# Low halves of five gate weight units per layer built by a ScalarE negated copy and a GpSimd accumulating DMA

A Trainium2 kernel in raw Bass, reviewed for correctness before it was run.

## The reference

~~~python
import math
import jax, jax.numpy as jnp
from jax import lax
import numpy as np
D_MODEL = 1024
BATCH = 1
SEQ = 256
DEPTH = 2
N_HEADS = 8
QK_NOPE_DIM = 64
QK_ROPE_DIM = 32
V_HEAD_DIM = 64
Q_LORA_RANK = 384
KV_LORA_RANK = 256
ROPE_THETA = 10000.0
Q_BLOCK = 128
CONV_CHANNELS = 512
CONV_WIDTH = 31
POOL_WINDOWS = (2, 4, 8, 16)
POOL_GROUPS = 4
POOL_CHANNELS = 512
POOL_GROUP_DIM = POOL_CHANNELS // POOL_GROUPS
N_BRANCHES = 3
D_FF = -(-8 * D_MODEL // (3 * 256)) * 256
EPS = 1e-6
IN_WIDTHS = (Q_LORA_RANK, KV_LORA_RANK, QK_ROPE_DIM, 2 * CONV_CHANNELS, POOL_CHANNELS, N_BRANCHES * D_MODEL)
D_IN = sum(IN_WIDTHS)
kernel_name = "hybrid_mla_conformer_pool_gated_block"
def rms_norm(x, g):
    x32 = x.astype(jnp.float32)
    y = x32 * lax.rsqrt(jnp.mean(x32 * x32, axis=-1, keepdims=True) + EPS)
    return (y * g.astype(jnp.float32)).astype(x.dtype)
def layer_norm(x, g, b):
    x32 = x.astype(jnp.float32)
    mu = jnp.mean(x32, axis=-1, keepdims=True)
    xc = x32 - mu
    y = xc * lax.rsqrt(jnp.mean(xc * xc, axis=-1, keepdims=True) + EPS)
    return (y * g.astype(jnp.float32) + b.astype(jnp.float32)).astype(x.dtype)
def rope_tables(positions):
    inv_freq = ROPE_THETA ** (-jnp.arange(0, QK_ROPE_DIM, 2, dtype=jnp.float32) / QK_ROPE_DIM)
    ang = positions.astype(jnp.float32)[..., None] * inv_freq
    return jnp.cos(ang), jnp.sin(ang)
def apply_rope(x, cos, sin):
    x32 = x.astype(jnp.float32)
    half = x32.shape[-1] // 2
    x1, x2 = x32[..., :half], x32[..., half:]
    out = jnp.concatenate([x1 * cos - x2 * sin, x2 * cos + x1 * sin], axis=-1)
    return out.astype(x.dtype)
def mla_branch(c_q, c_kv, k_rope_raw, cos, sin, q_norm, w_uq, kv_norm, w_uk, w_uv, w_o):
    B, S, _ = c_q.shape
    q = (rms_norm(c_q, q_norm) @ w_uq).reshape(B, S, N_HEADS, QK_NOPE_DIM + QK_ROPE_DIM)
    q_nope = q[..., :QK_NOPE_DIM]
    q_rope = apply_rope(q[..., QK_NOPE_DIM:], cos[:, :, None, :], sin[:, :, None, :])
    c_kv_n = rms_norm(c_kv, kv_norm)
    k_nope = (c_kv_n @ w_uk).reshape(B, S, N_HEADS, QK_NOPE_DIM)
    v = (c_kv_n @ w_uv).reshape(B, S, N_HEADS, V_HEAD_DIM)
    k_rope = apply_rope(k_rope_raw, cos, sin)
    nb = S // Q_BLOCK
    qn_blocks = q_nope.reshape(B, nb, Q_BLOCK, N_HEADS, QK_NOPE_DIM).transpose(1, 0, 2, 3, 4)
    qr_blocks = q_rope.reshape(B, nb, Q_BLOCK, N_HEADS, QK_ROPE_DIM).transpose(1, 0, 2, 3, 4)
    starts = jnp.arange(nb, dtype=jnp.int32) * Q_BLOCK
    key_idx = jnp.arange(S, dtype=jnp.int32)
    scale = 1.0 / math.sqrt(QK_NOPE_DIM + QK_ROPE_DIM)
    def attend(args):
        qn, qr, start = args
        s = jnp.einsum('bqhd,bkhd->bhqk', qn, k_nope) + jnp.einsum('bqhr,bkr->bhqk', qr, k_rope)
        s = s.astype(jnp.float32) * scale
        q_idx = start + jnp.arange(Q_BLOCK, dtype=jnp.int32)
        causal = key_idx[None, :] <= q_idx[:, None]
        s = jnp.where(causal[None, None], s, -jnp.inf)
        p = jax.nn.softmax(s, axis=-1).astype(v.dtype)
        return jnp.einsum('bhqk,bkhd->bqhd', p, v)
    o = lax.map(attend, (qn_blocks, qr_blocks, starts))
    o = o.transpose(1, 0, 2, 3, 4).reshape(B, S, N_HEADS * V_HEAD_DIM)
    return o @ w_o
def conv_branch(u, conv_w, conv_b, ln_g, ln_b, w_out):
    a, g = jnp.split(u, 2, axis=-1)
    h = a * jax.nn.sigmoid(g)
    h = lax.conv_general_dilated(h, conv_w[:, None, :], window_strides=(1,),
                                 padding=[(CONV_WIDTH - 1, 0)],
                                 dimension_numbers=('NWC', 'WIO', 'NWC'),
                                 feature_group_count=CONV_CHANNELS) + conv_b
    h = jax.nn.silu(layer_norm(h, ln_g, ln_b))
    return h @ w_out
def pool_branch(u, pool_w, pool_scale, w_out):
    B, S, _ = u.shape
    u32 = u.astype(jnp.float32).reshape(B, S, POOL_GROUPS, POOL_GROUP_DIM)
    cs = jnp.cumsum(u32, axis=1)
    t = jnp.arange(S, dtype=jnp.int32)
    outs = []
    for gi, w in enumerate(POOL_WINDOWS):
        c = cs[:, :, gi]
        lag = jnp.pad(c, ((0, 0), (w, 0), (0, 0)))[:, :S]
        count = jnp.minimum(t + 1, w).astype(jnp.float32)[None, :, None]
        outs.append((c - lag) / count)
    pooled = jnp.stack(outs, axis=2)
    d = (pooled - u32).astype(u.dtype)
    m = jnp.einsum('bsgc,gcd->bsgd', d, pool_w).reshape(B, S, POOL_CHANNELS) * pool_scale
    return m @ w_out
def mixer_sublayer(x, cos, sin, norm_pre, w_in, q_norm, w_uq, kv_norm, w_uk, w_uv, w_attn_o,
                   conv_w, conv_b, conv_ln_g, conv_ln_b, w_conv_o, pool_w, pool_scale, w_pool_o,
                   w_mix_o, norm_post):
    B, S, D = x.shape
    h = rms_norm(x, norm_pre)
    z = h @ w_in
    split_at = [int(v) for v in np.cumsum(IN_WIDTHS)[:-1]]
    c_q, c_kv, k_r, u_conv, u_pool, gate_logits = jnp.split(z, split_at, axis=-1)
    y_attn = mla_branch(c_q, c_kv, k_r, cos, sin, q_norm, w_uq, kv_norm, w_uk, w_uv, w_attn_o)
    y_conv = conv_branch(u_conv, conv_w, conv_b, conv_ln_g, conv_ln_b, w_conv_o)
    y_pool = pool_branch(u_pool, pool_w, pool_scale, w_pool_o)
    gates = jax.nn.sigmoid(gate_logits.astype(jnp.float32)).astype(x.dtype).reshape(B, S, N_BRANCHES, D)
    merged = gates[:, :, 0] * y_attn + gates[:, :, 1] * y_conv + gates[:, :, 2] * y_pool
    return rms_norm(merged @ w_mix_o, norm_post)
def ffn_sublayer(x, norm_pre, w_gate, w_up, w_down, norm_post):
    h = rms_norm(x, norm_pre)
    y = (jax.nn.silu(h @ w_gate) * (h @ w_up)) @ w_down
    return rms_norm(y, norm_post)
def setup_inputs(seed: int = 0) -> dict:
    key = jax.random.key(seed)
    ks = jax.random.split(key, 32)
    L, D = DEPTH, D_MODEL
    def dense(k, shape, fan_in):
        return jax.random.normal(k, shape, jnp.float32) * fan_in ** -0.5
    def gain(k, shape):
        return 1.0 + 0.02 * jax.random.normal(k, shape, jnp.float32)
    x = jax.random.normal(ks[0], (BATCH, SEQ, D), jnp.float32)
    offsets = jax.random.randint(ks[1], (BATCH, 1), 0, 4096, dtype=jnp.int32)
    positions = offsets + jnp.arange(SEQ, dtype=jnp.int32)[None, :]
    return {
        "x": x,
        "positions": positions,
        "mix_norm_pre": gain(ks[2], (L, D)),
        "w_in": dense(ks[3], (L, D, D_IN), D),
        "q_norm": gain(ks[4], (L, Q_LORA_RANK)),
        "w_uq": dense(ks[5], (L, Q_LORA_RANK, N_HEADS * (QK_NOPE_DIM + QK_ROPE_DIM)), Q_LORA_RANK),
        "kv_norm": gain(ks[6], (L, KV_LORA_RANK)),
        "w_uk": dense(ks[7], (L, KV_LORA_RANK, N_HEADS * QK_NOPE_DIM), KV_LORA_RANK),
        "w_uv": dense(ks[8], (L, KV_LORA_RANK, N_HEADS * V_HEAD_DIM), KV_LORA_RANK),
        "w_attn_o": dense(ks[9], (L, N_HEADS * V_HEAD_DIM, D), N_HEADS * V_HEAD_DIM),
        "conv_w": dense(ks[10], (L, CONV_WIDTH, CONV_CHANNELS), CONV_WIDTH),
        "conv_b": 0.02 * jax.random.normal(ks[11], (L, CONV_CHANNELS), jnp.float32),
        "conv_ln_g": gain(ks[12], (L, CONV_CHANNELS)),
        "conv_ln_b": 0.02 * jax.random.normal(ks[13], (L, CONV_CHANNELS), jnp.float32),
        "w_conv_o": dense(ks[14], (L, CONV_CHANNELS, D), CONV_CHANNELS),
        "pool_w": dense(ks[15], (L, POOL_GROUPS, POOL_GROUP_DIM, POOL_GROUP_DIM), POOL_GROUP_DIM),
        "pool_scale": 1.0 + 0.1 * jax.random.normal(ks[16], (L, POOL_CHANNELS), jnp.float32),
        "w_pool_o": dense(ks[17], (L, POOL_CHANNELS, D), POOL_CHANNELS),
        "w_mix_o": dense(ks[18], (L, D, D), D),
        "mix_norm_post": gain(ks[19], (L, D)),
        "ffn_norm_pre": gain(ks[20], (L, D)),
        "w_gate": dense(ks[21], (L, D, D_FF), D),
        "w_up": dense(ks[22], (L, D, D_FF), D),
        "w_down": dense(ks[23], (L, D_FF, D), D_FF),
        "ffn_norm_post": gain(ks[24], (L, D)),
    }
def reference(x, positions, mix_norm_pre, w_in, q_norm, w_uq, kv_norm, w_uk, w_uv, w_attn_o,
              conv_w, conv_b, conv_ln_g, conv_ln_b, w_conv_o, pool_w, pool_scale, w_pool_o,
              w_mix_o, mix_norm_post, ffn_norm_pre, w_gate, w_up, w_down, ffn_norm_post):
    cos, sin = rope_tables(positions)
    h = x
    for l in range(DEPTH):
        h = h + mixer_sublayer(h, cos, sin, mix_norm_pre[l], w_in[l], q_norm[l], w_uq[l], kv_norm[l],
                               w_uk[l], w_uv[l], w_attn_o[l], conv_w[l], conv_b[l], conv_ln_g[l],
                               conv_ln_b[l], w_conv_o[l], pool_w[l], pool_scale[l], w_pool_o[l],
                               w_mix_o[l], mix_norm_post[l])
        h = h + ffn_sublayer(h, ffn_norm_pre[l], w_gate[l], w_up[l], w_down[l], ffn_norm_post[l])
    return h
_drawn_inputs = setup_inputs
def setup_inputs(seed=0):
    import zlib
    import numpy as np
    out = dict(_drawn_inputs(seed))
    spreads = {}
    factors = {'q_norm': 8.0,
     'kv_norm': 8.0,
     'conv_ln_g': 12.088,
     'conv_ln_b': 21.094,
     'ffn_norm_post': 3.576,
     'pool_scale': 3.719}
    for name, (base, spread) in spreads.items():
        noise = np.random.default_rng([zlib.crc32(name.encode()), seed]).standard_normal(out[name].shape)
        drawn = base * np.exp(spread * noise) if base else spread * noise
        out[name] = __import__('jax').numpy.asarray(drawn.astype(out[name].dtype))
    for name, factor in factors.items():
        out[name] = (out[name] * factor).astype(out[name].dtype)
    return out
~~~

## The kernel before

This version passed the check below.

Parts that the change does not touch are left out, as marked.

~~~python
from contextlib import ExitStack
import concourse.bass as bass
import numpy as np
from concourse import mybir
F32 = mybir.dt.float32
F32R = mybir.dt.float32r
I32 = mybir.dt.int32
ALU = mybir.AluOpType
ACT = mybir.ActivationFunctionType
AX_X = mybir.AxisListType.X
P = 128
LAYERS, SEQ, D = 2, 256, 1024
TOK = SEQ // P
KD = D // P
HEADS, NOPE, ROPE, VDIM = 8, 64, 32, 64
QK = NOPE + ROPE
HR = ROPE // 2
Q_RANK, KV_RANK = 384, 256
CONV, TAPS = 512, 31
CT = CONV // P
POOL_WINDOWS = (2, 4, 8, 16)
D_FF = 2816
FT = D_FF // P
EPS = 1e-6
MASKED = -2.0 ** 127
LARGEST = 3.4028234e38
TWO_PI = 6.283185307179586
PI_BELOW = 3.1415925
ROUND = 12582912.0
TURN = (6.28125, 0.0019350051879882812, 3.01991598196e-07)
WU = 1024
RING = 5
(U_G, U_A, U_CQ, U_CKV, U_Q, U_POOL, U_K, U_V, U_GATE, U_POOLO, U_ATTNO, U_CONVO, U_MIX, U_FFN,
 U_LAST, U_DOWN, UNITS) = (0, 4, 8, 12, 16, 19, 23, 24, 25, 49, 53, 57, 61, 69, 109, 113, 135)
CKV_W = KV_RANK + ROPE
FULL_CHUNKS = 5
LAST_W = D_FF - 512 * FULL_CHUNKS
CHUNKS = FULL_CHUNKS + 1
BLK = 32
QUADS = P // BLK
HEAD_MOVES = QUADS * (QK // BLK)
POOL_LO = {(l, u) for l in range(LAYERS) for u in (U_FFN, U_FFN + 1)}
POOL_LO |= {(l, u) for l in range(1, LAYERS) for u in (0, 1)}
def on_pool(g):
    return (g // UNITS, g % UNITS) in POOL_LO
def lo_count(g):
    return sum(on_pool(i) == on_pool(g) for i in range(g + 1))
PAIR = (("G", "CQ", "Q", "K", "GATE0", "GATE2", "GATE4", "POOLO", "ATTNO", "CONVO", "MIX",
         "F0", "F1", "F2", "F3", "F4", "FL", "DOWN"),
        ("A", "CKV", "POOL", "V", "GATE1", "GATE3", "GATE5", "POOLO", "ATTNO", "CONVO", "MIX",
         "F0", "F1", "F2", "F3", "F4", "DOWN"))
WIDE = ("MIX", "DOWN")
WARM = 13
LAST_UNIT = (
    {"G": 3, "CQ": 11, "Q": 18, "K": 23, "GATE0": 28, "GATE2": 36, "GATE4": 44, "POOLO": 50, "ATTNO": 54,
     "CONVO": 58, "MIX": 68, "F0": 72, "F1": 80, "F2": 88, "F3": 96, "F4": 104, "FL": 112, "DOWN": 134},
    {"A": 7, "CKV": 15, "POOL": 22, "V": 24, "GATE1": 32, "GATE3": 40, "GATE5": 48, "POOLO": 52, "ATTNO": 56,
     "CONVO": 60, "F0": 76, "F1": 84, "F2": 92, "F3": 100, "F4": 108})
FULL = (len(PAIR[0]), len(PAIR[1]) - len(WIDE))
FREED = tuple(len(uses) - len(WIDE) for uses in PAIR)
def freed(pair, use):
    before = PAIR[pair][:PAIR[pair].index(use)]
    return len([u for u in before if u not in WIDE])
def fulls(pair, use):
    upto = PAIR[pair][:PAIR[pair].index(use) + 1]
    return len([u for u in upto if pair == 0 or u not in WIDE])
TP = (["X0", "X1", "X2", "X3", "HC0", "HC1", "CQ0", "CQ1",
       "MT0", "MT1", "P0", "P1", "P2", "P3", "P4", "V0", "P5", "P6", "P7", "V1",
      "M0", "M1", "M2", "M3", "F0", "F1", "F2", "F3"])
TPN = {name: n for n, name in enumerate(TP)}
T_USES = len(TP)
HI_OF = [n for n in TP if n[:2] != "HC" and n[0] != "P"]
MUL_OF = [n for n in TP if n[0] in "XF"]
TP_FULL = T_USES // 2
TP_GIVEN = 2
M_Q, M_D, M_STAT = 0, 1, 2
M_USES = 3
R_X, R_CQ, R_CKV, R_MIX, R_F, R_DOWN, NSTAT = 0, 2, 4, 6, 8, 10, 12
STAT_WIDTH = [D, D, Q_RANK, Q_RANK, KV_RANK, KV_RANK, D, D, D, D, D, D]
C_PRE, C_PREF, C_QN, C_KVN, C_PS, C_CB, C_LG, C_LB, C_CW, NPAR = 0, 8, 16, 19, 21, 25, 29, 33, 37, 161
K_ID, K_FREQ, K_ONE, K_MASK, K_BAND, NCONST = 0, 128, 144, 272, 528, 2064
BANDW = SEQ + P
H_CQ, H_CKV, H_O, H_POOL, H_CONV = 0, 3, 5, 9, 13
STEPS = HEADS // 2 * TOK
TAP_ORDER = [(c, k) for k in range(TAPS) for c in range(CT)]
GATES = 24
V_AFTER = (14, 22)
# ... lines 88 to 92 left out
MT_AFTER, MEAN_AFTER = 2, 22
# ... lines 94 to 102 left out
def build(nc, W, pool_w, par_d, const_d, gain_d, x_d, xc_d, pos_d, out_d):
    with ExitStack() as ctx:
        def sb(name, shape, dt=F32):
            return ctx.enter_context(nc.sbuf_tensor(name, shape, dt))
        def sem(name):
            return ctx.enter_context(nc.semaphore(name))
        raw = sb("raw", [P, RING, WU])
        w_hi = sb("w_hi", [P, RING, WU], F32R)
        w_lo = sb("w_lo", [P, RING, WU], F32R)
# ... lines 112 to 118 left out
        const = sb("const", [P, NCONST])
        par = sb("par", [P, LAYERS, NPAR])
        sg = sb("sg", [P, TOK, 512])
        u_hc = sb("u_hc", [P, 2, TOK, 512])
# ... lines 123 to 132 left out
        pos_f = sb("pos_f", [P, TOK])
        ssq = sb("ssq", [P, LAYERS * NSTAT])
        mean2 = sb("mean2", [P, LAYERS * NSTAT])
        rstd_all = sb("rstd", [P, LAYERS * NSTAT])
        cvar = sb("cvar", [P, TOK])
        crstd = sb("crstd", [P, TOK])
        half = sb("half", [P, 1])
        minus = sb("minus", [P, 1])
        rhalf = sb("rhalf", [P, LAYERS * TOK])
        nmx = sb("nmx", [P, 2, 2])
        rsum = sb("rsum", [P, 2, 2])
# ... lines 144 to 155 left out
        placed_q = [qk_flat[:, 512 * i:512 * (i + 1)] for i in range(QUADS - 1)] + [gates[:, 1, 512:1024]]
        turned_r, placed_r = u_sb[:, 0, :], u_sb[:, 1, :]
        rope_a, rope_b = hc[:, 0, :], hc[:, 1, :]
        xc = hc[:, :, :].rearrange("p t n -> p (t n)").rearrange("p (c n) -> p c n", c=CT)
        sq = sg[:, :, :].rearrange("p t n -> p (t n)").rearrange("p (c n) -> p c n", c=CT)
        hid = u_sb
        x_cols = gates[:, :, 2 * D - KD:3 * D]
        turned, placed = (gates[:, i, 0:D].rearrange("p (q t k j) -> p q t k j", q=QUADS, t=TOK, k=4)
                          for i in range(2))
        cq = gates[:, :, D:D + Q_RANK + CKV_W]
        csum, cprod = (u_sb[:, i, :].rearrange("p (a n) -> p a n", a=2) for i in range(2))
        ident = const[:, K_ID:K_ID + P]
        ones = const[:, K_ONE:K_ONE + P]
        mask = const[:, K_MASK:K_MASK + SEQ]
        acc = ctx.enter_context(nc.psum_tensor("acc", [P, 4, 512], F32))
        tp = ctx.enter_context(nc.psum_tensor("tp", [P, 2, 512], F32))
        misc = ctx.enter_context(nc.psum_tensor("misc", [P, 2, 512], F32))
        raw_in = [sem(f"raw_in{s}") for s in range(RING)]
        first_in = sem("first_in")
        first_hi = sem("first_hi")
        first_lo = sem("first_lo")
        hi_done = sem("hi_done")
        lo_done = sem("lo_done")
        pool_lo = sem("pool_lo")
        unit_used = sem("unit_used")
        full = [sem(f"full{b}") for b in range(2)]
        free = [sem(f"free{b}") for b in range(4)]
        tp_full = [sem(f"tp_full{b}") for b in range(2)]
        tp_free = [sem(f"tp_free{b}") for b in range(2)]
        tp_hi = sem("tp_hi")
        mul_done = sem("mul_done")
        misc_full = [sem(f"misc_full{b}") for b in range(2)]
        misc_free = [sem(f"misc_free{b}") for b in range(2)]
        const_in = sem("const_in")
        late_in = sem("late_in")
        x_in = [sem(f"x_in{t}") for t in range(TOK)]
        xc_in = [[sem(f"xc_in{t}{h}") for h in range(2)] for t in range(TOK)]
        par_in = sem("par_in")
        pos_in = sem("pos_in")
        zeros_set = sem("zeros_set")
        setup = sem("setup")
        ang_ready = sem("ang_ready")
        tables = sem("tables")
        half_set = sem("half_set")
        rhalf_done = sem("rhalf_done")
        x_ready = [sem(f"x_ready{t}") for t in range(TOK)]
        ssq_done = sem("ssq_done")
        r_done = sem("r_done")
        mean_done = sem("mean_done")
# ... lines 205 to 239 left out
        csilu = sem("csilu")
        conv_hi = sem("conv_hi")
        conv_lo = sem("conv_lo")
        s_done = sem("s_done")
        max_done = sem("max_done")
        exp_done = sem("exp_done")
        inv_done = sem("inv_done")
        shared_out = sem("shared_out")
        summed = sem("summed")
        merged = sem("merged")
        stored = sem("stored")
        between_r = nc.dram_tensor("between_r", (QUADS, P, TOK * KV_RANK // QUADS), F32, kind="Internal").ap()
        block = ctx.enter_context(nc.Block())
        def tokens(t):
            return slice(t * P, (t + 1) * P)
        def probs(n, i):
            hp, t = n // 2, n % 2
            at = 768 * (hp % 2) + 2 * P * t + i * (t + 1) * P
            return qk_flat[:, at:at + (t + 1) * P]
        def split3(ap, a):
            return ap.rearrange("p (a b) -> p a b", a=a)
        def f(ap):
            return ap.bitcast(F32)
        def lo_ready(eng, g):
            eng.wait_ge(pool_lo if on_pool(g) else lo_done, lo_count(g))
        def acc_full(eng, l, b, use):
            pair, t = b // 2, b % 2
            if use in WIDE:
                pair, t = 0, b // 2
            if t == 0:
                eng.wait_ge(full[pair], l * FULL[pair] + fulls(pair, use))
            else:
                eng.wait_ge(unit_used, l * UNITS + LAST_UNIT[pair][use] + 1)
        def acc_freed(eng, l, b, use):
            eng.wait_ge(free[b], l * FREED[b // 2] + freed(b // 2, use) + 1)
        def tp_filled(eng, l, n):
            eng.wait_ge(tp_full[n % 2], l * TP_FULL + n // 2 + 1 - TP_GIVEN)
        def tp_emptied(eng, l, n):
            eng.wait_ge(tp_free[n % 2], l * (T_USES // 2) + n // 2 + 1)
        def hid_tiles(j):
            return slice(4 * j, min(4 * j + 4, FT))
        def placed_for(j, t):
            k = hid_tiles(j)
            return placed[:, :, t, 0:k.stop - k.start, :].rearrange("p q k j -> p k q j")
        def hid_part(dst, j, t):
            return dst[:, hid_tiles(j), tokens(t)].rearrange("p k (q j) -> p k q j", q=QUADS)
        def move_keys(eng, l, part):
            for h in range(2):
                eng.wait_ge(misc_full[h], l * 2 + 1)
            for i in range(HEAD_MOVES // 2 * part, HEAD_MOVES // 2 * (part + 1)):
                c, q = divmod(i, QUADS)
                eng.wait_ge(k_turned, l * (QK // BLK) + c + 1)
                eng.dma_start(u_hc[BLK * c:BLK * (c + 1), q // 2, q % 2, :], turned_k[c][BLK * q:BLK * (q + 1), :]
                              ).then_inc(k_in[part], 16)
        def r_blocks(buf):
# ... lines 295 to 297 left out
        def r_part(dst, t):
            return dst[:, H_CKV:H_CKV + KV_RANK // P, tokens(t)].rearrange("p k (q j) -> p k q j", q=QUADS)
        def hi_stored(eng, l, n):
            eng.wait_ge(tp_hi, l * len(HI_OF) + HI_OF.index(TP[n]) + 1)
        def misc_emptied(eng, l, b, use):
            eng.wait_ge(misc_free[b], l * M_USES + use + 1)
        def stat_ready(eng, l, n):
            eng.wait_ge(r_done, l * NSTAT + n + 1)
        def given_x(name):
            t, h = divmod(int(name[1:]), 2)
# ... lines 308 to 311 left out
        def _(sp):
# ... lines 313 to 318 left out
            def load(l, u, width):
                g = l * UNITS + u
                if g >= RING:
                    lo_ready(sp, g - RING)
                sp.dma_start(raw[:, g % RING, 0:width], W[g * P:(g + 1) * P, 0:width]
                             ).then_inc(raw_in[g % RING], 16)
            def load_gain(l, n):
                if l or n:
# ... lines 327 to 376 left out
            for t in range(TOK):
                for h in range(2):
                    sp.wait_ge(x_ready[t], 4 * (LAYERS - 1) + 3 + h)
                    k = slice(512 * h, 512 * (h + 1))
                    sp.dma_start(out_d[t * P:(t + 1) * P, k], x[:, t, k]).then_inc(stored, 16)
            sp.wait_ge(stored, 16 * 2 * TOK)
        @block.tensor
        def _(pe):
# ... lines 385 to 388 left out
            XT, HT = (xT_hi, xT_lo), (hT_hi, hT_lo)
# ... lines 390 to 401 left out
            for l in range(LAYERS):
# ... lines 403 to 456 left out
                def first_group(u0, name, use, then):
# ... lines 458 to 467 left out
                    def high(i, t):
                        if i < 4 and i % 2 == 0:
                            pe.wait_ge(tp_hi, hi0 + 2 * t + i // 2)
                        if t == 0:
                            pe.wait_ge(hi_done, base + u0 + i + 1)
                        return products(i, t, xT_hi, w_hi)
                    def low_x(i, t, last):
# ... lines 475 to 481 left out
                    for t in range(TOK):
                        bank_free(t, use)
                        if given and t == 0:
# ... lines 485 to 488 left out
                            products(0, 0, xT_hi, w_lo, tiles=(0,))
                            pe.wait_ge(hi_done, base + u0 + 1)
                            products(0, 0, xT_hi, w_hi, tiles=(1,))
                            low_x(0, 0, False)
# ... lines 493 to 715 left out
                    col_group(U_FFN + 8 * j, 4, 2, 512, 0, f"F{j}", XT)
                    col_group(U_FFN + 8 * j + 4, 4, 2, 512, 1, f"F{j}", XT)
                col_group(U_LAST, 4, 2, 2 * LAST_W, 0, "FL", XT)
                def down_waits(i, t):
                    if i % 4 == 0:
                        pe.wait_ge(hid_lo, TOK * (l * CHUNKS + i // 4) + t + 1)
                wide_group(U_DOWN, FT, "DOWN", HT, down_waits,
                           (lambda: x_transposes(l + 1, "X", 0)) if l + 1 < LAYERS else None)
        @block.scalar
        def _(act):
            act.dma_start(raw[:, 0, :], W[0:P, :]).then_inc(first_in, 16)
            act.preload_act_table(ACT.Sigmoid)
            for l in range(LAYERS):
                base = l * UNITS
                def hi(u):
                    g = base + u
                    s, width = g % RING, unit_width(u)
                    act.wait_ge(raw_in[s], 16 * (g // RING + (s > 0)))
                    if g >= RING:
                        act.wait_ge(unit_used, g - RING + 1)
                    for first, end, col in unit_scales(u) or [(0, width, None)]:
                        by = 1.0 if col is None else par[:, l, col:col + 1]
                        ins = act.activation(w_hi[:, s, first:end], raw[:, s, first:end], ACT.Copy, scale=by)
                    ins.then_inc(hi_done, 1)
                def his(first, last):
                    for u in range(first, last):
                        hi(u)
                def bank(b, use):
                    acc_full(act, l, b, use)
                def stat(n):
                    stat_ready(act, l, n)
                    return rstd(l, n)
                def square(n, src, scale=1.0, at=None):
                    i = (l if at is None else at) * NSTAT + n
                    if i:
                        act.wait_ge(ssq_done, i)
                    act.activation(junk[:, 0:src.shape[-1]], src, ACT.Square, scale=scale,
                                   accum_out=ssq[:, i:i + 1]).then_inc(ssq_done, 1)
                def hi_scaled(name, dst):
                    act.wait_ge(mul_done, l * len(MUL_OF) + MUL_OF.index(name) + 1)
                    w = dst.shape[1] * dst.shape[2]
                    src = given_x(name) if l == 0 and name[0] == "X" else tp[:, TPN[name] % 2, 0:w]
                    act.activation(dst, split3(src, dst.shape[1]), ACT.Copy).then_inc(tp_hi, 1)
                def hi_T(name, dst, by=1.0):
                    n = TPN[name]
                    tp_filled(act, l, n)
                    w = dst.shape[1] * dst.shape[2]
                    act.activation(dst, split3(tp[0:dst.shape[0], n % 2, 0:w], dst.shape[1]), ACT.Copy, scale=by
                                   ).then_inc(tp_hi, 1)
                def wide_square(at, n, t, use):
# ... lines 766 to 782 left out
                if l == 0:
                    def hi_first(h):
                        c = slice(512 * h, 512 * (h + 1))
                        act.wait_ge(first_in, 16)
                        act.activation(w_hi[:, 0, c], raw[:, 0, c], ACT.Copy).then_inc((first_hi, hi_done)[h], 1)
                    hi_first(0)
                    hi_scaled("X0", xT_hi[:, 0:4, tokens(0)])
# ... lines 790 to 802 left out
                bank(0, "G")
                act.activation(sg[:, 0, :], acc[:, 0, :], ACT.Sigmoid, scale=stat(R_X)).then_inc(free[0], 1)
                his(6, 8)
                bank(1, "G")
                act.activation(sg[:, 1, :], acc[:, 1, :], ACT.Sigmoid, scale=stat(R_X + 1)).then_inc(free[1], 1)
                act.preload_act_table(ACT.Tanh if l else ACT.Sin)
                his(8, 12)
                if l == 0:
                    act.wait_ge(pad_zero, 1)
                for t in range(TOK):
                    n = TPN["HC0"] + t
                    tp_filled(act, l, n)
                    act.activation(hcT[:, :, TAPS - 1 + t * P:TAPS - 1 + (t + 1) * P],
                                   split3(tp[:, n % 2, :], CT), ACT.Copy).then_inc(tp_free[n % 2], 1)
                his(12, 16)
                for t in range(TOK):
                    bank(t, "CQ")
                    act.activation(cq[:, t, 0:Q_RANK], acc[:, t, 0:Q_RANK], ACT.Copy,
                                   scale=rstd(l, R_X + t)).then_inc(free[t], 1)
                if l == 0:
                    act.wait_ge(par_in, 16)
# ... lines 824 to 830 left out
                for t in range(TOK):
                    bank(2 + t, "CKV")
                    act.activation(cq[:, t, Q_RANK:Q_RANK + CKV_W], acc[:, 2 + t, 0:CKV_W], ACT.Copy,
                                   scale=rstd(l, R_X + t)).then_inc(free[2 + t], 1)
                his(20, 22)
                for t in range(TOK):
# ... lines 837 to 847 left out
                for half_ in range(2):
                    for t in range(TOK):
                        bank(t, "Q")
                        src, done = ((acc, free), (misc, misc_free))[half_]
                        act.activation(q_sb[:, t, 384 * half_:384 * (half_ + 1)], src[:, t, 0:384], ACT.Copy,
                                       scale=stat(R_CQ + t)).then_inc(done[t], 1)
                act.wait_ge(r_in, 16 * QUADS * (l + 1))
                for t in range(TOK):
                    act.activation(r_part(hT_hi, t), r_placed(t), ACT.Copy).then_inc(r_hi, 1)
                his(23, 26)
                act.wait_ge(r_lo, TOK * (l + 1))
                for t in range(TOK):
                    bank(2 + t, "POOL")
                    act.activation(u_sb[:, t, :], acc[:, 2 + t, :], ACT.Copy,
                                   scale=rstd(l, R_X + t)).then_inc(free[2 + t], 1)
                def store_q(q):
                    act.wait_ge(q_in, 16 * HEAD_MOVES * (l + 1))
                    src = placed_q[q][0:QK, :].rearrange("p (t h j) -> p t h j", t=TOK, h=HEADS)
                    act.activation(q_t[0:QK, :, :, q * BLK:(q + 1) * BLK], src, ACT.Copy).then_inc(q_stored, 1)
                his(26, 27)
                for t in range(TOK):
                    bank(t, "K")
                    act.activation(k_sb[:, t, :].rearrange("p (h d) -> p h d", h=HEADS)[:, :, 0:NOPE],
                                   acc[:, t, :].rearrange("p (h d) -> p h d", h=HEADS), ACT.Copy,
                                   scale=stat(R_CKV + t)).then_inc(k_nope, 1)
                    act.wait_ge(k_nope, l * TOK + (t + 1))
                    act.sem_inc(free[t], 1)
                for h in range(2):
                    act.wait_ge(misc_full[h], l * 2 + 1)
                    act.activation(pooled[:, 2 * h:2 * h + 2, :], split3(misc[:, h, :], 2),
                                   ACT.Copy).then_inc(misc_free[h], 1)
                his(27, 28)
                for t in range(TOK):
                    bank(2 + t, "V")
                    act.activation(v_sb[:, t, :], acc[:, 2 + t, :], ACT.Copy,
                                   scale=rstd(l, R_CKV + t)).then_inc(free[2 + t], 1)
                his(28, 29)
                def conv_square():
                    act.wait_ge(centred, l + 1)
                    act.activation(sq[:, :, :], xc, ACT.Square).then_inc(sq_done, 1)
                def conv_silu():
# ... lines 889 to 892 left out
                    act.wait_ge(csilu, l * CT + CT)
                    act.activation(hT_hi[:, H_CONV:H_CONV + CT, :], sq[:, :, :], ACT.Copy).then_inc(conv_hi, 1)
                def share_out(n):
                    act.wait_ge(inv_done, l * STEPS + (n + 1))
# ... lines 897 to 900 left out
                def store_p(m):
# ... lines 902 to 906 left out
                    act.activation(pT[:, hp % 2, :, t * P:t * P + keys], split3(tp[:, n % 2, 0:2 * keys], 2),
                                   ACT.Copy).then_inc(tp_free[n % 2], 1)
                def exponentials(n):
                    keys = (n % 2 + 1) * P
# ... lines 911 to 959 left out
                def hi_hidden(j):
                    act.wait_ge(place_in, 16 * QUADS * QUADS * (l * CHUNKS + j + 1))
                    for t in range(TOK):
                        act.activation(hid_part(hT_hi, j, t), placed_for(j, t), ACT.Copy).then_inc(hid_hi, 1)
                his(74, 77)
                for t in range(TOK):
                    bank(t, "F0")
                    act.activation(sg[:, t, :], acc[:, t, :], ACT.Silu, scale=stat(R_F + t)
                                   ).then_inc(free[t], 1)
                his(77, 81)
                for j in range(1, FULL_CHUNKS):
                    his(U_FFN + 8 * j + 4, U_FFN + 8 * j + 8)
                    for t in range(TOK):
                        bank(t, f"F{j}")
                        acc_freed(act, l, 2 + t, f"F{j - 1}")
                        act.activation(sg[:, t, :], acc[:, t, :], ACT.Silu, scale=rstd(l, R_F + t)
                                       ).then_inc(free[t], 1)
                    his(U_FFN + 8 * j + 8, U_FFN + 8 * j + 10)
# ... lines 978 to 980 left out
                for t in range(TOK):
                    bank(t, "FL")
                    acc_freed(act, l, 2 + t, "F4")
                    act.activation(sg[:, t, 0:LAST_W], acc[:, t, 0:LAST_W], ACT.Silu, scale=rstd(l, R_F + t)
                                   ).then_inc(last_silu, 1)
                act.preload_act_table(ACT.Sigmoid)
# ... lines 987 to 990 left out
                his(128, 135)
            wide_square(LAYERS - 1, R_DOWN, 0, "DOWN")
            i = LAYERS * NSTAT - 1
            act.wait_ge(half_full, 1)
            act.wait_ge(ssq_done, i)
            act.activation(junk[:, 0:512], acc[:, 2, :], ACT.Square, scale=D ** -0.5,
                           accum_out=end_sq[:, 0:1]).then_inc(half_sq, 1)
            act.wait_ge(half_sq, 1)
            acc_full(act, LAYERS - 1, 2, "DOWN")
            act.activation(junk[:, 0:512], acc[:, 3, :], ACT.Square, scale=D ** -0.5,
                           accum_out=ssq[:, i:i + 1]).then_inc(ssq_done, 1)
        @block.vector
        def _(dve):
            dve.memset(diag[:, :], 0.0).then_inc(zeros_set, 1)
            dve.memset(hcT[:, :, 0:TAPS - 1], 0.0).then_inc(pad_zero, 1)
            def post_norm(l, t, which):
                n = (R_MIX, R_DOWN)[which] + t
                at = l * 8 + which * 4 + 2 * t
                dve.wait_ge(gain_in, 16 * (2 * l + which + 1))
                for h in range(2):
                    if at == 8 * LAYERS - 2 and h == 0:
                        dve.wait_ge(half_sq, 1)
                    else:
                        dve.wait_ge(ssq_done, l * NSTAT + n + 1)
                    k = slice(512 * h, 512 * (h + 1))
                    dve.tensor_tensor(acc[:, 2 * t + h, :], acc[:, 2 * t + h, :], gain[:, k], ALU.mult
                                      ).then_inc(yg_done, 1)
                stat_ready(dve, l, n)
                for h in range(2):
                    k = slice(512 * h, 512 * (h + 1))
                    dve.wait_ge(yg_done, at + h + 1)
                    dve.scalar_tensor_tensor(out=x[:, t, k], in0=acc[:, 2 * t + h, :], scalar=rstd(l, n),
                                             in1=x[:, t, k], op0=ALU.mult, op1=ALU.add).then_inc(x_ready[t], 1)
            for l in range(LAYERS):
                base = l * UNITS
                def lo(u):
                    g = base + u
                    if on_pool(g):
                        return
                    s, width = g % RING, unit_width(u)
                    dve.wait_ge(hi_done, g + 1)
                    for first, end, col in unit_scales(u) or []:
                        ins = dve.scalar_tensor_tensor(
                            out=w_lo[:, s, first:end], in0=raw[:, s, first:end], scalar=par[:, l, col:col + 1],
                            in1=f(w_hi[:, s, first:end]), op0=ALU.mult, op1=ALU.subtract)
                    if not unit_scales(u):
                        ins = dve.tensor_tensor(w_lo[:, s, 0:width], raw[:, s, 0:width], f(w_hi[:, s, 0:width]),
                                                ALU.subtract)
                    ins.then_inc(lo_done, 1)
                def los(first, last):
                    for u in range(first, last):
                        lo(u)
                def scaled(name, tiles, width, col):
                    n = TPN[name]
                    if l == 0 and name[0] == "X":
                        t, h = divmod(int(name[1:]), 2)
                        dve.wait_ge(xc_in[t][h], 16)
                        g, v = x_cols[:, 0, 4 * h:4 * h + 4], given_x(name)
                    else:
                        tp_filled(dve, l, n)
                        g, v = par[:, l, col:col + tiles], tp[:, n % 2, 0:tiles * width]
                    g = g.unsqueeze(2).to_broadcast((P, tiles, width))
# ... lines 1053 to 1071 left out
                def rope(dst, src):
# ... lines 1073 to 1083 left out
                    if n < HEADS:
                        a, b = (v.to_broadcast((P, TOK, HEADS, ROPE)) for v in (a, b))
                    return dve.tensor_tensor(dst, a, b, ALU.add)
                tapped = [0]
                def taps(count):
# ... lines 1089 to 1108 left out
                else:
# ... lines 1110 to 1112 left out
                    def lo_first(h):
                        c = slice(512 * h, 512 * (h + 1))
                        dve.wait_ge((first_hi, hi_done)[h], 1)
                        dve.tensor_tensor(w_lo[:, 0, c], raw[:, 0, c], f(w_hi[:, 0, c]), ALU.subtract
                                          ).then_inc((first_lo, lo_done)[h], 1)
                    scaled("X0", 4, P, C_PRE)
                    scaled("X1", 4, P, C_PRE + 4)
# ... lines 1120 to 1209 left out
                def conv_var():
                    dve.wait_ge(misc_full[1], l * 2 + 2)
                    dve.tensor_scalar(cvar[:, :], misc[:, 1, 0:TOK], EPS, None, ALU.add).then_inc(var_in, 1)
                    dve.wait_ge(cstd, l + 1)
                    for t in range(TOK):
# ... lines 1215 to 1261 left out
                def merge(h):
                    for t in range(TOK):
# ... lines 1264 to 1266 left out
                        dve.tensor_tensor(gates[:, t, 512 * h:512 * (h + 1)], g,
                                          gates[:, t, 2 * D + 512 * h:2 * D + 512 * (h + 1)],
                                          ALU.add).then_inc(merged, 1)
                los(53, 54)
                conv_var()
# ... lines 1272 to 1360 left out
        def _(pool):
# ... lines 1362 to 1369 left out
            def angles():
# ... lines 1371 to 1374 left out
                for which, shift in ((4, 0.0), (5, 0.25)):
# ... lines 1376 to 1380 left out
                    for c in TURN:
                        link(pool.tensor_scalar(part, turns, c, None, ALU.mult))
                        link(pool.tensor_tensor(back, src, part, ALU.subtract))
                        src = back
                    link(pool.tensor_scalar(back, back, shift * TWO_PI, PI_BELOW, ALU.add, ALU.min))
                    link(pool.tensor_scalar(ang[:, which], back, -PI_BELOW, None, ALU.max))
                pool.sem_inc(ang_ready, 1)
            for l in range(LAYERS):
                base = l * UNITS
                def norm(n, at=None):
                    i = (l if at is None else at) * NSTAT + n
                    pool.wait_ge(ssq_done, i + 1)
                    by = float(QK) if n in (R_CQ, R_CQ + 1) else 1.0
                    pool.tensor_scalar(mean2[:, i:i + 1], ssq[:, i:i + 1], by / STAT_WIDTH[n], by * EPS,
                                       ALU.mult, ALU.add).then_inc(mean_done, 1)
                    pool.wait_ge(mean_done, i + 1)
                    pool.tensor_tensor(rstd_all[:, i:i + 1], mean2[:, i:i + 1], half[:, :], ALU.pow
                                       ).then_inc(r_done, 1)
                def lo(u):
                    g = base + u
                    assert on_pool(g)
                    s = g % RING
                    pool.wait_ge(hi_done, g + 1)
                    pool.tensor_tensor(w_lo[:, s, :], raw[:, s, :], f(w_hi[:, s, :]), ALU.subtract
                                       ).then_inc(pool_lo, 1)
                if l == 0:
                    pool.wait_ge(hi_done, 5)
# ... lines 1408 to 1415 left out
                    lo(0)
                    lo(1)
                    norm(R_DOWN + 1, l - 1)
                    norm(R_X)
                    norm(R_X + 1)
                for t in range(TOK):
                    i = l * NSTAT + R_X + t
                    stat_ready(pool, l, R_X + t)
                    pool.tensor_scalar(rhalf[:, l * TOK + t:l * TOK + t + 1], rstd_all[:, i:i + 1], 0.5, 0.0,
                                       ALU.mult, ALU.add).then_inc(rhalf_done, 1)
                if l == 0:
                    pool.wait_ge(const_in, 16)
                    pool.wait_ge(pos_in, 16)
                    angles()
                norm(R_CQ)
                norm(R_CQ + 1)
                norm(R_CKV)
                norm(R_CKV + 1)
                pool.wait_ge(q_turned, (l + 1) * (QK // BLK))
                for c in range(QK // BLK):
                    for q in range(QUADS):
                        pool.dma_start(placed_q[q][BLK * c:BLK * (c + 1), :], turned_q[c][BLK * q:BLK * (q + 1), :]
                                       ).then_inc(q_in, 16)
                move_keys(pool, l, 0)
                for n in range(STEPS):
                    pool.wait_ge(exp_done, l * STEPS + (n + 1))
                    pool.tensor_tensor(rinv[:, n % 2, :], rsum[:, n % 2, :], minus[:, :].to_broadcast((P, 2)),
                                       ALU.pow).then_inc(inv_done, 1)
                def tile_sum(src, which):
                    halves = cprod[:, :, :]
                    pool.tensor_tensor(halves, src[:, 0:2, :], src[:, 2:4, :], ALU.add).then_inc(csum_done, 1)
                    pool.wait_ge(csum_done, l * 4 + 2 * which + 1)
                    pool.tensor_tensor(csum[:, which, :], cprod[:, 0, :], cprod[:, 1, :], ALU.add
                                       ).then_inc(csum_done, 1)
                pool.wait_ge(conv_dve, (l + 1) * len(TAP_ORDER))
                tile_sum(cacc, 0)
                pool.wait_ge(sq_done, l + 1)
                pool.wait_ge(csum_done, l * 4 + 2)
                tile_sum(sq, 1)
                pool.wait_ge(var_in, l + 1)
                pool.tensor_tensor(crstd[:, :], cvar[:, :], half[:, :].to_broadcast((P, TOK)), ALU.pow
                                   ).then_inc(cstd, 1)
                for h in range(2):
                    for t in range(TOK):
                        acc_freed(pool, l, 2 * h + t, "ATTNO")
                        s = gates[:, t, 2 * D + 512 * h:2 * D + 512 * (h + 1)]
                        pool.tensor_tensor(s, s, gates[:, t, 512 * h:512 * (h + 1)], ALU.add
                                           ).then_inc(summed, 1)
                norm(R_MIX)
                lo(U_FFN)
                lo(U_FFN + 1)
                norm(R_MIX + 1)
                norm(R_F)
                norm(R_F + 1)
            norm(R_DOWN, LAYERS - 1)
            i = LAYERS * NSTAT - 1
            pool.wait_ge(half_sq, 1)
            pool.tensor_scalar(end_sq[:, 1:2], end_sq[:, 0:1], 1.0, EPS, ALU.mult, ALU.add).then_inc(half_mean, 1)
            pool.wait_ge(half_mean, 1)
            pool.wait_ge(ssq_done, i + 1)
            pool.tensor_tensor(mean2[:, i:i + 1], ssq[:, i:i + 1], end_sq[:, 1:2], ALU.add).then_inc(mean_done, 1)
            pool.wait_ge(mean_done, i + 1)
            pool.tensor_tensor(rstd_all[:, i:i + 1], mean2[:, i:i + 1], half[:, :], ALU.pow).then_inc(r_done, 1)
# ... lines 1479 to 1486 left out
def weight_stream(a):
    out = np.zeros((LAYERS, UNITS, P, WU), np.float32)
    def put(u0, w, per):
        L, K, n = w.shape
# ... lines 1491 to 1503 left out
    for g in range(6):
        put(U_GATE + 4 * g, gate[:, :, 512 * g:512 * (g + 1)], 2)
    for g in range(2):
        n = slice(512 * g, 512 * (g + 1))
# ... lines 1508 to 1540 left out
def kernel(**inputs):
# ... lines 1542 to 1555 left out
    args = [nc.dram_tensor(name, v.shape, mybir.dt.from_np(v.dtype), kind="ExternalInput").ap()
            for name, v in arrays.items()]
    out = nc.dram_tensor("out_rows", (SEQ, D), F32, kind="ExternalOutput").ap()
# ... lines 1559 to 1562 left out
~~~

## The change

The change takes load off VectorE during attention. For the second unit of gate groups 1 to 5, ScalarE writes the rounded negative of the raw weights into `w_lo`. A DMA issued from GpSimd then adds the raw weights onto it, which leaves raw minus high. Two new semaphores, `minus_hi` and `dma_lo`, carry the hand-offs, and the five DMAs are placed after the first five softmax inversions on GpSimd.

~~~diff
--- before.py
+++ after.py
@@ -42,10 +42,15 @@
 POOL_LO = {(l, u) for l in range(LAYERS) for u in (U_FFN, U_FFN + 1)}
 POOL_LO |= {(l, u) for l in range(1, LAYERS) for u in (0, 1)}
 def on_pool(g):
     return (g // UNITS, g % UNITS) in POOL_LO
+DMA_LO = {(l, U_GATE + 4 * j + 1) for l in range(LAYERS) for j in range(1, 6)}
+def on_dma(g):
+    return (g // UNITS, g % UNITS) in DMA_LO
+def lo_maker(g):
+    return "pool" if on_pool(g) else "dma" if on_dma(g) else "vector"
 def lo_count(g):
-    return sum(on_pool(i) == on_pool(g) for i in range(g + 1))
+    return sum(lo_maker(i) == lo_maker(g) for i in range(g + 1))
 PAIR = (("G", "CQ", "Q", "K", "GATE0", "GATE2", "GATE4", "POOLO", "ATTNO", "CONVO", "MIX",
          "F0", "F1", "F2", "F3", "F4", "FL", "DOWN"),
         ("A", "CKV", "POOL", "V", "GATE1", "GATE3", "GATE5", "POOLO", "ATTNO", "CONVO", "MIX",
          "F0", "F1", "F2", "F3", "F4", "DOWN"))
@@ -176,8 +181,10 @@
         first_lo = sem("first_lo")
         hi_done = sem("hi_done")
         lo_done = sem("lo_done")
         pool_lo = sem("pool_lo")
+        minus_hi = sem("minus_hi")
+        dma_lo = sem("dma_lo")
         unit_used = sem("unit_used")
         full = [sem(f"full{b}") for b in range(2)]
         free = [sem(f"free{b}") for b in range(4)]
         tp_full = [sem(f"tp_full{b}") for b in range(2)]
@@ -260,9 +267,12 @@
             return ap.rearrange("p (a b) -> p a b", a=a)
         def f(ap):
             return ap.bitcast(F32)
         def lo_ready(eng, g):
-            eng.wait_ge(pool_lo if on_pool(g) else lo_done, lo_count(g))
+            if on_dma(g):
+                eng.wait_ge(dma_lo, 16 * lo_count(g))
+            else:
+                eng.wait_ge(pool_lo if on_pool(g) else lo_done, lo_count(g))
         def acc_full(eng, l, b, use):
             pair, t = b // 2, b % 2
             if use in WIDE:
                 pair, t = 0, b // 2
@@ -736,8 +746,10 @@
                     for first, end, col in unit_scales(u) or [(0, width, None)]:
                         by = 1.0 if col is None else par[:, l, col:col + 1]
                         ins = act.activation(w_hi[:, s, first:end], raw[:, s, first:end], ACT.Copy, scale=by)
                     ins.then_inc(hi_done, 1)
+                    if on_dma(g):
+                        act.activation(w_lo[:, s, :], raw[:, s, :], ACT.Copy, scale=-1.0).then_inc(minus_hi, 1)
                 def his(first, last):
                     for u in range(first, last):
                         hi(u)
                 def bank(b, use):
@@ -1024,9 +1036,9 @@
             for l in range(LAYERS):
                 base = l * UNITS
                 def lo(u):
                     g = base + u
-                    if on_pool(g):
+                    if on_pool(g) or on_dma(g):
                         return
                     s, width = g % RING, unit_width(u)
                     dve.wait_ge(hi_done, g + 1)
                     for first, end, col in unit_scales(u) or []:
@@ -1436,12 +1448,19 @@
                     for q in range(QUADS):
                         pool.dma_start(placed_q[q][BLK * c:BLK * (c + 1), :], turned_q[c][BLK * q:BLK * (q + 1), :]
                                        ).then_inc(q_in, 16)
                 move_keys(pool, l, 0)
+                def lo_added(u):
+                    g = base + u
+                    s = g % RING
+                    pool.wait_ge(minus_hi, lo_count(g))
+                    pool.dma_start(f(w_lo[:, s, :]), raw[:, s, :], accum_op=ALU.add).then_inc(dma_lo, 16)
                 for n in range(STEPS):
                     pool.wait_ge(exp_done, l * STEPS + (n + 1))
                     pool.tensor_tensor(rinv[:, n % 2, :], rsum[:, n % 2, :], minus[:, :].to_broadcast((P, 2)),
                                        ALU.pow).then_inc(inv_done, 1)
+                    if n < 5:
+                        lo_added(U_GATE + 4 * n + 5)
                 def tile_sum(src, which):
                     halves = cprod[:, :, :]
                     pool.tensor_tensor(halves, src[:, 0:2, :], src[:, 2:4, :], ALU.add).then_inc(csum_done, 1)
                     pool.wait_ge(csum_done, l * 4 + 2 * which + 1)
~~~

## The check

The check is the build for the chip, then a run in the instruction-level simulator with its race detector on. The run must end, and the outputs must be finite and agree with the reference within bounds. The ways it can end:

A. it passes
B. a data race: two accesses to the same memory (SBUF, PSUM or DRAM) that nothing orders, a PSUM bank conflict among them
C. a semaphore race: a wait that different increments can meet, or an increment or clear that is not ordered with a wait and can change what the wait sees
D. deadlock or hang: instructions wait on each other for ever, whether the build finds the cycle, the simulator stops, or the run times out
E. NaN or inf turns up in an output or on the way
F. wrong values: finite, but they differ from the reference by more than the check allows
G. a read of memory that was never written or still holds another tile's data, or an access out of bounds
H. the build refuses the kernel: no space, an operand or instruction that the hardware rules do not allow, or a check of the builder such as low-precision accumulation
I. the chip stops the program with an error

## The review, before the run

**Unit set and counts.** `DMA_LO` holds units 30, 34, 38, 42 and 46. `lo_added(U_GATE + 4 * n + 5)` for n = 0..4 names the same five. `lo_count` now counts per maker, so `minus_hi` reaches 5 per layer and `dma_lo` reaches 80 per layer. VectorE skips exactly these units, and its `lo_done` counts shrink to match. Safe.

**`w_lo` reuse.** The negated copy follows `act.wait_ge(unit_used, g - RING + 1)`, so TensorE has finished with the slot's previous low half. The DMA follows `minus_hi`. Safe on the write side.

**`raw` reuse.** The load of g + 5 goes through `lo_ready(sp, g)`, now `dma_lo >= 16 * lo_count(g)`. The DMA's own read of `raw` is ordered through ScalarE's `raw_in` wait. This is sound only if the `dma_lo` wait really means that DMA.

**Numerics and form.** Round to nearest is symmetric, so the copy with `scale=-1.0` holds minus `w_hi`. The add then gives the exact residue. The gate units appear to have full width and no column scale. The accumulate is issued from GpSimd, and `f(w_lo...)` avoids a dtype cast. A small risk remains that the build wants a float32r operand produced by a rounding instruction.

**`dma_lo` shared by successive DMAs (least trusted).** The Trainium skill's page on DMA says that a DMA's 16 increments arrive separately. With two DMAs in flight on one semaphore, a wait for the first can be met partly by the second. So DMA g + 4 must not be issued until DMA g is known to be complete.

- GpSimd issues DMA g without waiting on `dma_lo`. Before DMA g + 4 it waits only on `exp_done` and `minus_hi`.
- `minus_hi` for g + 4 follows ScalarE's wait for `unit_used >= (g + 4) - 5 + 1 = g`. That proves units up to g - 1 are used, not g.
- The raw load of g + 4 waits on the low half of g - 1, again one unit short.
- With numbers: the copy for unit 34 needs unit 29 used, while TensorE may still be waiting for `dma_lo >= 16` on unit 30. The DMA for 34 may therefore be outstanding beside the DMA for 30.
- A spacing of five units would close this through `unit_used`. The spacing is four.

An earlier ScalarE or `exp_done` dependency on TensorE work after unit g could restore the order. Visible ScalarE code usually converts three or four units beyond a group before draining it, as in `his(12, 16)` before "CQ" ending at 11. That makes such an edge doubtful for all four successive pairs in a layer. The older code keeps separate semaphores for such loads (`raw_in[s]`, `x_in[t]`, `xc_in[t][h]`) or waits for a whole batch (`q_in`).

**GpSimd blocking.** GpSimd cannot do inversion n + 1 before it has seen `minus_hi` for gate index 4n + 5. Inversion 5 thus needs the conversion of gate index 21, which needs gate index 16 used. ScalarE's `share_out(5)` waits on inversion 5. If `share_out(5)` precedes that conversion on ScalarE, or transpose P5 precedes the end of gate index 16 on TensorE, the engines wait on each other for ever. Inversion 4 has the same form, with conversion 17 and gate index 12. `V_AFTER = (14, 22)` and the order of `TP` suggest P4 at or before 14 and P5 soon after, so the margin is thin. The deciding lines are left out.

**Coverage.** `hi_done` still fires once per unit. The negated copy writes all of `w_lo[:, s, :]`, so nothing uninitialised is read. The ten DMAs stay far below the descriptor limits.

Chances: A 0.27, B 0.05, C 0.36, D 0.22, E 0.01, F 0.03, G 0.01, H 0.04, I 0.01.

Forecast: C

## The result

The version failed with a semaphore race.

~~~text
SemaphoreRace: Pool (I-8348) increments semaphore 112:dma_lo from 16 to 32 and is not ordered after SP (I-146)'s wait for it >= 16, which can be met by Pool (I-8344) (incremented it to 16) and also by this update: on hardware the wait may pass after either.
~~~

## The repair

A later version passed the same check. Against the failing version:

~~~diff
--- before.py
+++ after.py
@@ -1447,25 +1447,28 @@
                 for c in range(QK // BLK):
                     for q in range(QUADS):
                         pool.dma_start(placed_q[q][BLK * c:BLK * (c + 1), :], turned_q[c][BLK * q:BLK * (q + 1), :]
                                        ).then_inc(q_in, 16)
                 move_keys(pool, l, 0)
                 def lo_added(u):
                     g = base + u
                     s = g % RING
                     pool.wait_ge(minus_hi, lo_count(g))
+                    if lo_count(g) > 1:
+                        pool.wait_ge(dma_lo, 16 * (lo_count(g) - 1))
                     pool.dma_start(f(w_lo[:, s, :]), raw[:, s, :], accum_op=ALU.add).then_inc(dma_lo, 16)
+                lo_added(U_GATE + 5)
                 for n in range(STEPS):
                     pool.wait_ge(exp_done, l * STEPS + (n + 1))
                     pool.tensor_tensor(rinv[:, n % 2, :], rsum[:, n % 2, :], minus[:, :].to_broadcast((P, 2)),
                                        ALU.pow).then_inc(inv_done, 1)
-                    if n < 5:
-                        lo_added(U_GATE + 4 * n + 5)
+                    if n % 2:
+                        lo_added(U_GATE + 2 * n + 7)
                 def tile_sum(src, which):
                     halves = cprod[:, :, :]
                     pool.tensor_tensor(halves, src[:, 0:2, :], src[:, 2:4, :], ALU.add).then_inc(csum_done, 1)
                     pool.wait_ge(csum_done, l * 4 + 2 * which + 1)
                     pool.tensor_tensor(csum[:, which, :], cprod[:, 0, :], cprod[:, 1, :], ALU.add
                                        ).then_inc(csum_done, 1)
                 pool.wait_ge(conv_dve, (l + 1) * len(TAP_ORDER))
                 tile_sum(cacc, 0)
                 pool.wait_ge(sq_done, l + 1)
~~~

## Which parts matter

Each of these was run through the same check:

- only the part of the repair at lines 1456 to 1457 (from `pool.dma_start(f(w_lo[:, s, :]), raw[:, s, :], accum_op=ALU.add).then_`) of the failing version: failed with a data race ("RaceCondition: Single-core race (core 0) / READ(raw) without proper synchronization with prior op WRITE(raw) that updates raw_in0 to 112, but this READ only waited on raw_in0 >= 96. Both are SDMA packets (numbered per (queue, engine) ring, over the whole run, in the order their producers registered them): prior is packets on HWDGE queue of SP (qSPDynamicHW) engines 0,1,2,3,4,5,6,7,8,9,10,11,12,13,14,15 (#53 on engine 0); current is packets on SWDGE queue 0 (qPoolDynamic) engines 0,1,2,3,4,5,6,7,8,9,10,11,12,13,14,15 (#23 on engine 0): different DMA queue")
- only the part of the repair at lines 1461 to 1462 (from `if n < 5:`) of the failing version: deadlocked ("DeadlockException: Deadlock detected! / simulate(): machine quiescent with 43 timeline(s) still parked — deadlock: /   core 0 I-1726: parked on DeviceAcquire { device: Engine { engine: PE, component: WAIT_STAGE }, role: OTHER, parts: DeviceParts { mask: 65535, mode: 0 } }")

## Why

**The fault.** All the accumulating DMAs share one semaphore: `pool.dma_start(f(w_lo[:, s, :]), raw[:, s, :], accum_op=ALU.add).then_inc(dma_lo, 16)`. GpSimd issues the next one without knowing that the previous one has finished.

**The message, by arithmetic.** The update from 16 to 32 is the second `dma_lo` DMA, for unit 34 of layer 0, and the one that reached 16 is the first, for unit 30. SP has one visible wait for 16 on `dma_lo`. It is in `load` for unit 35, where `lo_ready(sp, g - RING)` names unit 30, just before slot 0 of `raw` is overwritten.

GpSimd issues the DMA for unit 34 after two visible waits, on `exp_done` and on `minus_hi`. `minus_hi` reaches 2 at the negated copy of unit 34. That copy needs `unit_used >= 30`, which covers units 0 to 29, and the `raw` load of unit 34. SP issues that load before the load of unit 35, and it depends on unit 29's low half.

Both edges stop one unit short of unit 30. The units are four apart in a ring of five, so the ring does not order them. The path behind `exp_done` is partly left out, but the tool's verdict shows that it gives no order either.

The two DMAs can therefore be in flight together, and increments of the second can help to meet SP's wait for 16.

**What removes it.** `pool.wait_ge(dma_lo, 16 * (lo_count(g) - 1))` under `if lo_count(g) > 1:`. The DMA for unit 34 is now issued only once `dma_lo` holds 16. Only unit 30's DMA has contributed by then, so SP's wait cannot pass before that DMA is complete. This is a cure: it orders the DMAs themselves and does not merely quiet the check.

**The rest of the repair.** `lo_added(U_GATE + 5)` and `if n % 2:` with `lo_added(U_GATE + 2 * n + 7)` cover the same five units: 30 before the loop, then 34, 38, 42 and 46 after inversions 1, 3, 5 and 7. Unit 34 keeps its place after inversion 1 with the same `exp_done` and `minus_hi` waits. By the code, then, the new placement adds no edge for the reported pair. It changes how long GpSimd may be held up between inversions.

**The runs of parts.** Neither isolates the wait.

- The part at 1456 to 1457 adds the wait and the early call but keeps the old loop, so unit 30 is added twice. Its count is 1, so the new guard skips the wait. The repeat relies on `raw_in0 >= 96` (16 × 6, unit 30's load), while unit 35's load takes it to 112 (16 × 7). That is the reported data race.
- The part at 1461 to 1462 drops unit 30. Layer 0 then gets four DMAs, 64 in all, while `lo_ready` for unit 46 asks for 80. In SP's code that wait guards the load of unit 51, ahead of the MIX loads from unit 61. In GpSimd's code the next `dma_lo` DMA is in layer 1, behind `norm(R_MIX)` of layer 0. SP thus waits for GpSimd, and GpSimd for data behind SP's wait. The tool names only a parked PE instruction, so which wait stopped first is not shown.

These runs show that the early call and the new loop condition must go together.

**Not settled.** The two-line wait with the old placement is the smallest candidate, not run. Whether the old placement would then deadlock, and whether the later pairs would also have been reported, is not shown.

## On a chip

Yes, it could do harm if the two DMAs overlap in time. The Trainium skill's page "DMA: Bandwidth & Descriptors" says that each of the 16 engines posts its own increment, and that two DMAs in flight on one semaphore let a wait pass before the earlier has landed, seen on trn2 as stale partitions. By the code, SP could then overwrite `raw` while unit 30's accumulate still reads it; that these DMAs overlap on a chip is not run.

## The review in hindsight

The review chose C and named the cause. The deciding step was to test each possible ordering edge with numbers: the copy for unit 34 needs only unit 29 used, and "The raw load of g + 4 waits on the low half of g - 1, again one unit short." Its line "A spacing of five units would close this through `unit_used`. The spacing is four." is the missing order in brief. The tool reported the same pair, units 30 and 34.

The worked example put TensorE at the wait, while the tool named SP. The review had already quoted SP's wait under `raw` reuse, so this is not a real flaw. The possible rescue through `exp_done` was rightly left open, since the lines behind it are left out. The failing run reported the race and no deadlock, and nothing shown settles the deadlock concern for the old placement.

## What to carry to other kernels

When successive DMAs share one completion semaphore and a wait asks for only some of them, check that those it does not ask for are issued only after the count it asks for has been waited for, or give each in-flight DMA its own semaphore. An order inherited from a buffer ring must be counted: uses four apart in a ring of five are not ordered by the ring alone. When work items move to new places in a loop, list the items covered before and after; here one item done twice gave a data race and one left out gave a deadlock.
